# Transformer layer with state-space branch, windowed attention and gated per-layer input

A Trainium2 kernel in Tile, and a series of changes to it. Each change is traced through the code, then its result is given.

The kernel keeps activations transposed, with channels on partitions and 1024 tokens along the free dimension, and runs each product with a weight block as three F32R matmuls over high and low parts of both operands. Weight blocks stream through `w_st`, are split by `split_to`, and feed PSUM banks of the tags `mm` and `aux`. The state-space branch handles eight chunks of four groups: it stages inputs and outputs in the DRAM tiles `u_dr` and `y_dr`, builds tables per chunk, rotates the state, scans it and rotates it back. The attention branch handles eight blocks of 128 queries, each against its own key block and, after the first, the previous one, and `w_out`, a second norm and a gated projection finish the layer. SBUF tiles share slots by tag (`t16`, `t4`, `tr`, `tab`, `u` and others), and Tile derives the waits for a tile's data from the accesses to tiles.

## The inputs

The reference program's inputs, by name, type and shape:

~~~text
x: float32 [1, 1024, 1024]
p: float32 [1, 1, 1024, 256]
pre_norm_g: float32 [1, 1024]
w_in: float32 [1, 1024, 2304]
ssm_lam_re: float32 [1, 32, 64]
ssm_lam_im: float32 [1, 32, 64]
ssm_log_step: float32 [1, 32]
ssm_b_re: float32 [1, 32, 64, 16]
ssm_b_im: float32 [1, 32, 64, 16]
ssm_c_re: float32 [1, 32, 16, 64]
ssm_c_im: float32 [1, 32, 16, 64]
ssm_d: float32 [1, 512]
ssm_w_glu: float32 [1, 512, 512]
ssm_b_glu: float32 [1, 512]
attn_sinks: float32 [1, 8]
w_out: float32 [1, 1024, 1024]
post_norm_g: float32 [1, 1024]
pl_w_proj: float32 [1, 256, 1024]
pl_w_gate: float32 [1, 1024, 1024]
pl_b_gate: float32 [1, 1024]
~~~

## The kernel

This version passes the check below.

~~~python
import math
from contextlib import ExitStack
import numpy as np
import concourse.bass as bass
import concourse.tile as tile
from concourse import mybir
from concourse.masks import make_identity
F32 = mybir.dt.float32
F32R = mybir.dt.float32r
I32 = mybir.dt.int32
AF = mybir.ActivationFunctionType
ALU = mybir.AluOpType
AX = mybir.AxisListType
PSUM = bass.MemoryType.PSUM
DRAM = bass.MemoryType.DRAM
P = 128
D = 1024
T = 1024
KT = D // P
HALF = 512
G = 32
N = 64
PC = 16
CH = 8
NC = T // CH
EPS = 1e-6
HEADS = 8
NB = T // P
WB = 3
TR = 10
T4 = 4
MAGIC = 1.5 * 2.0**23
TWO_PI = 2.0 * math.pi
def _split_const(value, bits):
    m, e = math.frexp(value)
    return math.ldexp(math.floor(math.ldexp(m, bits)), e - bits)
PI_1 = _split_const(TWO_PI, 9)
PI_2 = _split_const(TWO_PI - PI_1, 11)
PI_3 = TWO_PI - PI_1 - PI_2
LN2_1 = _split_const(math.log(2.0), 11)
LN2_2 = math.log(2.0) - LN2_1
def layer_kernel(
    tc, xT, pT, w_in, w_glu, w_out, w_gate, w_proj, vecs, sinks,
    lam_re, lam_im, log_step, bc, ssm_d, out,
):
    nc = tc.nc
    V, S, Q, PE = nc.vector, nc.scalar, nc.gpsimd, nc.tensor
    with ExitStack() as top:
        cp = top.enter_context(tc.tile_pool(name="const", bufs=1))
        mp = top.enter_context(tc.tile_pool(name="main", bufs=1))
        pp = top.enter_context(tc.tile_pool(name="psum", bufs=4, space=PSUM))
        dp = top.enter_context(tc.tile_pool(name="scratch", bufs=1, space=DRAM))
        ident = cp.tile([P, P], F32, name="ident")
        make_identity(nc, ident)
        vec = cp.tile([P, 28], F32, name="vec")
        nc.scalar.dma_start(out=vec, in_=vecs)
        g_pre, g_post = vec[:, 0:8], vec[:, 8:16]
        hb_gate = cp.tile([P, 8], F32, name="hb_gate")
        hb_glu = cp.tile([P, 4], F32, name="hb_glu")
        def t16(shape, dt, name):
            return mp.tile(shape, dt, name=name, tag="t16", bufs=7)
        def t4(shape, dt, name):
            return mp.tile(shape, dt, name=name, tag="t4", bufs=T4)
        def t2(shape, dt, name, tag, bufs):
            return mp.tile(shape, dt, name=name, tag=tag, bufs=bufs)
        def bank(tag, shape=(P, 512)):
            return pp.tile(list(shape), F32, name="ps_" + tag, tag=tag)
        def split_to(hi, lo, t, eng=None):
            S.activation(hi, t, AF.Copy)
            (eng or V).tensor_tensor(out=lo, in0=t, in1=hi.bitcast(F32), op=ALU.subtract)
        def load_part(hi, lo, src, ks, eng=None):
            st = t2([P, ks.stop - ks.start, P], F32, "w_st", "w_st", 2)
            nc.sync.dma_start(out=st, in_=src[:, ks])
            split_to(hi, lo, st, eng)
        def load_split(src, kt, eng=None):
            w = []
            for k in range(0, kt, 4):
                n = min(4, kt - k)
                hi = t2([P, n, P], F32R, "w_hi", "w_hi", WB)
                lo = t2([P, n, P], F32R, "w_lo", "w_lo", WB)
                load_part(hi, lo, src, slice(k, k + n), eng)
                w.append((hi, lo))
            return w
        def product(ps, w, act, ks, first=True, last=True):
            ah, al = act
            for n, (kw, ka) in enumerate(ks):
                wh, wl = (t[:, kw % 4, :] for t in w[kw // 4])
                f, l = first and n == 0, last and n == len(ks) - 1
                for h, o in enumerate(ps):
                    PE.matmul(o, lhsT=wh, rhs=ah(ka, h), start=f, stop=False)
                for h, o in enumerate(ps):
                    PE.matmul(o, lhsT=wh, rhs=al(ka, h), start=False, stop=False)
                for h, o in enumerate(ps):
                    PE.matmul(o, lhsT=wl, rhs=ah(ka, h), start=False, stop=l)
        def by_half(tiles, n=4):
            return lambda k, h: tiles[k // n][:, k % n, h * HALF : (h + 1) * HALF]
        def row_rstd(sumsq, name):
            ps = bank("aux")
            for t in range(8):
                PE.matmul(ps[:, t : t + 1], lhsT=sumsq[:, t * P : (t + 1) * P],
                          rhs=ones_col, start=True, stop=True)
            v = cp.tile([P, 8], F32, name=name + "v")
            V.tensor_scalar(out=v, in0=ps[:, 0:8], scalar1=1.0 / D, scalar2=EPS, op0=ALU.mult, op1=ALU.add)
            sq = cp.tile([P, 8], F32, name=name + "s")
            S.activation(sq, v, AF.Sqrt)
            r = cp.tile([P, 8], F32, name=name + "r")
            V.reciprocal(out=r, in_=sq)
            e = cp.tile([P, 8], F32, name=name + "e")
            V.tensor_tensor(out=e, in0=r, in1=r, op=ALU.mult)
            V.tensor_tensor(out=e, in0=e, in1=v, op=ALU.mult)
            V.tensor_scalar(out=e, in0=e, scalar1=-0.5, scalar2=1.5, op0=ALU.mult, op1=ALU.add)
            V.tensor_tensor(out=r, in0=r, in1=e, op=ALU.mult)
            rb = t4([P, T], F32, name + "b")
            for h in range(2):
                pb = bank("aux")
                for t in range(4):
                    PE.matmul(pb[:, t * P : (t + 1) * P],
                              lhsT=r[:, 4 * h + t : 4 * h + t + 1].broadcast_to([P, P]),
                              rhs=ident, start=True, stop=True)
                S.copy(out=rb[:, h * HALF : (h + 1) * HALF], in_=pb)
            return rb
        ones_col = cp.tile([P, 1], F32, name="ones_col")
        V.memset(ones_col, 1.0)
        V.tensor_scalar(out=hb_gate, in0=vec[:, 16:24], scalar1=0.5, scalar2=None, op0=ALU.mult)
        V.tensor_scalar(out=hb_glu, in0=vec[:, 24:28], scalar1=0.5, scalar2=None, op0=ALU.mult)
        x_hi = [t16([P, 4, T], F32R, f"x_hi{i}") for i in range(2)]
        x_lo = [t16([P, 4, T], F32R, f"x_lo{i}") for i in range(2)]
        xact = (by_half(x_hi), by_half(x_lo))
        x_st = t16([P, 4, T], F32, "x_st")
        x_sq = t16([P, 4, T], F32, "x_sq")
        sumsq = x_sq[:, 0, :]
        def load_x(k):
            st = x_st[:, k % 4, :]
            nc.sync.dma_start(out=st, in_=xT[k * P : (k + 1) * P, :])
            hi, lo = x_hi[k // 4][:, k % 4, :], x_lo[k // 4][:, k % 4, :]
            S.activation(hi, st, AF.Copy, scale=g_pre[:, k : k + 1])
            V.scalar_tensor_tensor(out=lo, in0=st, scalar=g_pre[:, k : k + 1],
                                   in1=hi.bitcast(F32), op0=ALU.mult, op1=ALU.subtract)
            if k == 0:
                S.activation(sumsq, st, AF.Square)
            else:
                sq = x_sq[:, 1 + k % 3, :]
                S.activation(sq, st, AF.Square)
                Q.tensor_tensor(out=sumsq, in0=sumsq, in1=sq, op=ALU.add)
        u_dr = [dp.tile([P, CH, NC], F32, name=f"u_dr{c}") for c in range(4)]
        y_dr = [dp.tile([P, CH, NC], F32, name=f"y_dr{c}") for c in range(4)]
        z_dr = [dp.tile([P, CH, NC], F32, name=f"z_dr{c}") for c in range(4)]
        def evac_u(c, ps):
            u_sb = t4([P, CH, NC], F32, "u_sb")
            for h, o in enumerate(ps):
                V.tensor_tensor(
                    out=u_sb[:, :, h * 64 : (h + 1) * 64].rearrange("p j c -> p c j"),
                    in0=o.rearrange("p (c j) -> p c j", j=CH),
                    in1=rstd[:, h * HALF : (h + 1) * HALF].rearrange("p (c j) -> p c j", j=CH),
                    op=ALU.mult)
            nc.sync.dma_start(out=u_dr[c], in_=u_sb)
        def psum_pair(tag="mm"):
            return [bank(tag) for _ in range(2)]
        w012 = []
        for i in range(2):
            w012.append([(t2([P, 4, P], F32R, "w_hi", "w_hi", WB), t2([P, 4, P], F32R, "w_lo", "w_lo", WB)) for _ in range(2)])
        w2 = t16([P, 2, KT, P], F32R, "w_2")
        w012.append([(w2[:, 0, 4 * i : 4 * i + 4], w2[:, 1, 4 * i : 4 * i + 4]) for i in range(2)])
        ps012 = [psum_pair(), psum_pair(), psum_pair("aux")]
        load_x(0)
        for half in range(2):
            for i in range(3):
                load_part(*w012[i][half], w_in[i], slice(4 * half, 4 * half + 4))
            if half == 0:
                load_x(1)
                load_x(2)
        for k in range(3, KT):
            load_x(k)
        for k in range(KT):
            if k == KT - 1:
                rstd = row_rstd(sumsq, "pre")
            for i in range(3):
                product(ps012[i], w012[i], xact, [(k, k)], first=k == 0, last=k == KT - 1)
        for i in range(3):
            evac_u(i, ps012[i])
        def project(m):
            w = load_split(w_in[m], KT)
            ps = psum_pair()
            product(ps, w, xact, [(k, k) for k in range(KT)])
            return ps
        carved = []
        def small(shape, name):
            n = math.prod(shape[1:])
            if not carved or carved[1] + n > 512:
                carved[:] = [t2([P, 512], F32, "setup", "tr", TR), 0]
            t = carved[0][:, carved[1] : carved[1] + n]
            carved[1] += n
            return t if len(shape) == 2 else t.rearrange("p (a b) -> p a b", b=shape[2])
        def kept(shape, name):
            return cp.tile(shape, F32, name=name)
        sgn = cp.tile([P, 1], F32, name="sgn")
        V.memset(sgn[0:64], -1.0)
        V.memset(sgn[64:128], 1.0)
        lam = small([P, 2, G], "lam")
        lst = small([P, G], "lst")
        for h in range(2):
            r = slice(64 * h, 64 * h + 64)
            nc.scalar.dma_start(out=lam[r, 0, :], in_=lam_re)
            nc.scalar.dma_start(out=lam[r, 1, :], in_=lam_im)
        nc.scalar.dma_start(out=lst, in_=log_step.broadcast_to([P, G]))
        ddt = cp.tile([P, G], F32, name="ddt")
        V.memset(ddt, 0.0)
        nc.scalar.dma_start(out=ddt[0:PC], in_=ssm_d)
        def ts(o, i, s1, s2=None, op0=ALU.mult, op1=ALU.add):
            if s2 is None:
                V.tensor_scalar(out=o, in0=i, scalar1=s1, scalar2=None, op0=op0)
            else:
                V.tensor_scalar(out=o, in0=i, scalar1=s1, scalar2=s2, op0=op0, op1=op1)
        def tt(o, a, b, op, eng=None):
            (eng or V).tensor_tensor(out=o, in0=a, in1=b, op=op)
        def stt(o, a, s, b, op0, op1):
            V.scalar_tensor_tensor(out=o, in0=a, scalar=s, in1=b, op0=op0, op1=op1)
        def exp_exact(x, n, name, minus_one=None):
            ts(x, x, -87.0, 88.0, ALU.max, ALU.min)
            t = small([P, n], name + "t")
            kf = small([P, n], name + "k")
            ts(t, x, 1.0 / math.log(2.0), MAGIC + 127.0)
            ts(kf, t, -(MAGIC + 127.0), None, ALU.add)
            V.tensor_scalar(out=t.bitcast(I32), in0=t.bitcast(I32), scalar1=23, scalar2=None,
                            op0=ALU.logical_shift_left)
            stt(x, kf, -LN2_1, x, ALU.mult, ALU.add)
            stt(x, kf, -LN2_2, x, ALU.mult, ALU.add)
            p = kf
            ts(p, x, 1.0 / 5040.0)
            for d in (720.0, 120.0, 24.0, 6.0, 2.0, 1.0):
                stt(p, p, 1.0 / d, x, ALU.add, ALU.mult)
            e = small([P, n], name + "e")
            stt(e, p, 1.0, t, ALU.add, ALU.mult)
            if minus_one is not None:
                tt(p, p, t, ALU.mult)
                stt(minus_one, t, -1.0, p, ALU.add, ALU.add)
            return e
        step = exp_exact(lst, G, "st")
        ab = small([P, 2, G], "ab")
        tt(ab, lam, step.unsqueeze(1).broadcast_to([P, 2, G]), ALU.mult)
        ea = small([P, 2, G], "ea")
        ts(ea[:, 0, :], ab[:, 0, :], 1.0)
        ts(ea[:, 1, :], ab[:, 0, :], float(CH))
        em1 = small([P, 2 * G], "em1")
        ee = exp_exact(ea.rearrange("p a g -> p (a g)"), 2 * G, "ex", em1)
        r8 = kept([P, G], "r8")
        V.tensor_copy(out=r8, in_=ee[:, G : 2 * G])
        NA = 8
        ang = small([P, NA, G], "ang")
        ts(ang[:, 0, :], ab[:, 1, :], 1.0)
        for j in range(NA - 1):
            ts(ang[:, 1 + j, :], ab[:, 1, :], float(CH * 2**j))
        rot = small([P, NA, G], "rot")
        ts(rot, ang, 1.0 / TWO_PI, MAGIC)
        ts(rot, rot, -MAGIC, None, ALU.add)
        for c in (PI_1, PI_2, PI_3):
            stt(ang, rot, -c, ang, ALU.mult, ALU.add)
        ts(ang, ang, -3.1415925, 3.1415925, ALU.max, ALU.min)
        sn = small([P, NA, G], "sn")
        S.activation(sn, ang, AF.Sin)
        cm = rot
        S.activation(cm, ang, AF.Sin, scale=0.5)
        tt(cm, cm, cm, ALU.mult)
        ts(cm, cm, -2.0)
        cs = small([P, NA, G], "cs")
        ts(cs, cm, 1.0, None, ALU.add)
        L_re = kept([P, 9, G], "L_re")
        L_im = kept([P, 9, G], "L_im")
        V.memset(L_re[:, 0, :], 1.0)
        V.memset(L_im[:, 0, :], 0.0)
        tt(L_re[:, 1, :], ee[:, 0:G], cs[:, 0, :], ALU.mult)
        tt(L_im[:, 1, :], ee[:, 0:G], sn[:, 0, :], ALU.mult)
        f1 = small([P, G], "f1")
        f2 = small([P, G], "f2")
        co_re = small([P, G], "co_re")
        co_im = small([P, G], "co_im")
        num = small([P, G], "num")
        den = small([P, G], "den")
        tt(num, em1[:, 0:G], cs[:, 0, :], ALU.mult)
        tt(num, num, cm[:, 0, :], ALU.add)
        tt(den, lam[:, 0, :], lam[:, 0, :], ALU.mult)
        tt(f1, lam[:, 1, :], lam[:, 1, :], ALU.mult)
        tt(den, den, f1, ALU.add)
        V.reciprocal(out=den, in_=den)
        tt(f1, num, lam[:, 0, :], ALU.mult)
        tt(f2, L_im[:, 1, :], lam[:, 1, :], ALU.mult)
        tt(co_re, f1, f2, ALU.add)
        tt(co_re, co_re, den, ALU.mult)
        tt(f1, L_im[:, 1, :], lam[:, 0, :], ALU.mult)
        tt(f2, num, lam[:, 1, :], ALU.mult)
        tt(co_im, f1, f2, ALU.subtract)
        tt(co_im, co_im, den, ALU.mult)
        def cmul(o_re, o_im, a_re, a_im, b_re_, b_im_, shape, name, eng=None):
            n = math.prod(shape[1:])
            def temp():
                return t2([P, n], F32, name, "tab", 8).rearrange("p (a b) -> p a b", b=shape[2])
            t1, t2_, t3, t4_ = temp(), temp(), temp(), temp()
            tt(t1, a_re, b_re_, ALU.mult, eng)
            tt(t2_, a_im, b_im_, ALU.mult, eng)
            tt(t3, a_re, b_im_, ALU.mult, eng)
            tt(t4_, a_im, b_re_, ALU.mult, eng)
            tt(o_re, t1, t2_, ALU.subtract, eng)
            tt(o_im, t3, t4_, ALU.add, eng)
        def powers(lo, n, by):
            def b(t):
                return t[:, by : by + 1, :].broadcast_to([P, n, G])
            cmul(L_re[:, by + lo : by + lo + n, :], L_im[:, by + lo : by + lo + n, :],
                 L_re[:, lo : lo + n, :], L_im[:, lo : lo + n, :], b(L_re), b(L_im), [P, n, G], f"L{by}")
        powers(1, 1, 1)
        powers(1, 2, 2)
        powers(1, 4, 4)
        LB_re = kept([P, CH, G], "LB_re")
        LB_im = kept([P, CH, G], "LB_im")
        cmul(LB_re, LB_im, L_re[:, 0:CH, :], L_im[:, 0:CH, :],
             co_re.unsqueeze(1).broadcast_to([P, CH, G]), co_im.unsqueeze(1).broadcast_to([P, CH, G]),
             [P, CH, G], "LB")
        ts(LB_im, LB_im, sgn[:, 0:1])
        nsn = sn
        V.tensor_scalar(out=nsn, in0=sn, scalar1=sgn[:, 0:1], scalar2=-1.0, op0=ALU.mult, op1=ALU.mult)
        e0 = [kept([P, G, 16], "e0r"), kept([P, G, 16], "e0i")]
        e1 = [kept([P, G, 8], "e1r"), kept([P, G, 8], "e1i")]
        for e, base, levels in ((e0, 1, 4), (e1, 5, 3)):
            Q.memset(e[0][:, :, 0:1], 1.0)
            Q.memset(e[1][:, :, 0:1], 0.0)
            Q.tensor_copy(out=e[0][:, :, 1], in_=cs[:, base, :])
            Q.tensor_copy(out=e[1][:, :, 1], in_=nsn[:, base, :])
            for l in range(1, levels):
                n = 2**l
                w_re = cs[:, base + l, :].unsqueeze(2).broadcast_to([P, G, n])
                w_im = nsn[:, base + l, :].unsqueeze(2).broadcast_to([P, G, n])
                cmul(e[0][:, :, n : 2 * n], e[1][:, :, n : 2 * n], e[0][:, :, 0:n], e[1][:, :, 0:n],
                     w_re, w_im, [P, G, n], f"e{base}_{l}", Q)
        GB = 4
        WID = GB * NC
        def big(name, tag="tr"):
            return t2([P, WID], F32, name, tag, TR if tag == "tr" else 8)
        t_dr = dp.tile([240, 8, GB * PC], F32, name="t_dr")
        zero = t2([P, 8, GB * PC], F32, "zero", "tr", TR)
        V.memset(zero, 0.0)
        nc.sync.dma_start(out=t_dr[0:112], in_=zero[0:112])
        def tables(c):
            gs = slice(c * GB, (c + 1) * GB)
            def kt(L, lo):
                return L[:, lo : lo + CH, gs].rearrange("p k g -> p g k").unsqueeze(3).broadcast_to([P, GB, CH, PC])
            coef = t2([P, GB, 4, PC], F32, "coef", "coef", 2)
            nc.sync.dma_start(out=coef, in_=bc[:, gs])
            Q.tensor_scalar(out=coef[64:128, :, 2, :], in0=coef[64:128, :, 2, :], scalar1=-1.0, scalar2=None, op0=ALU.mult)
            def pb(n):
                return coef[:, :, n, :].unsqueeze(2).broadcast_to([P, GB, CH, PC])
            def view(t):
                return t.rearrange("p (g k q) -> p g k q", k=CH, q=PC)
            t1, mt = big("ta"), big("mt")
            tt(view(t1), kt(LB_re, 0), pb(0), ALU.mult)
            tt(view(mt), kt(LB_im, 0), pb(1), ALU.mult)
            tt(mt, mt, t1, ALU.add)
            t2_, qt = big("t2"), big("qt", "tab")
            tt(view(t2_), kt(L_re, 1), pb(2), ALU.mult)
            tt(view(qt), kt(L_im, 1), pb(3), ALU.mult)
            tt(qt, t2_, qt, ALU.subtract)
            m = big("m")
            ps = bank("aux")
            for g in range(GB):
                PE.transpose(ps[:, g * P : (g + 1) * P], mt[:, g * P : (g + 1) * P], ident)
            S.copy(out=m, in_=ps)
            ps = bank("aux")
            for g in range(GB):
                PE.matmul(ps[:, g * PC : (g + 1) * PC], lhsT=mt[:, g * P : (g + 1) * P],
                          rhs=coef[:, g, 2, :], start=True, stop=True)
            t7 = t2([P, GB, PC], F32, "t7", "t7", 2)
            tt(t7, ident[:, 0:PC].unsqueeze(1).broadcast_to([P, GB, PC]),
               ddt[:, gs].unsqueeze(2).broadcast_to([P, GB, PC]), ALU.mult)
            tt(t7, t7, ps[:, 0 : GB * PC].rearrange("p (g q) -> p g q", q=PC), ALU.add)
            nc.sync.dma_start(out=t_dr[112:240, c], in_=t7.rearrange("p g q -> p (g q)"))
            tp = big("tp")
            tpv = tp.rearrange("p (k e) -> p k e", k=CH)
            for i in range(CH):
                nc.sync.dma_start(out=tpv[:, i], in_=t_dr[PC * i : PC * i + P, c])
            tz = big("tz", "tab")
            S.copy(out=view(tz), in_=tp.rearrange("p (k g q) -> p g k q", k=CH, q=PC))
            co, si = big("co", "tab"), big("si", "tab")
            def ev(t):
                return t.rearrange("p (g a b) -> p g a b", a=8, b=16)
            def a_(t):
                return t[:, gs, :].unsqueeze(3).broadcast_to([P, GB, 8, 16])
            def b_(t):
                return t[:, gs, :].unsqueeze(2).broadcast_to([P, GB, 8, 16])
            t3 = big("t3")
            tt(ev(t3), a_(e1[1]), b_(e0[1]), ALU.mult)
            tt(ev(co), a_(e1[0]), b_(e0[0]), ALU.mult)
            tt(co, co, t3, ALU.subtract)
            t4_ = big("t4")
            tt(ev(t4_), a_(e1[0]), b_(e0[1]), ALU.mult)
            tt(ev(si), a_(e1[1]), b_(e0[0]), ALU.mult)
            tt(si, si, t4_, ALU.add)
            return m, qt, tz, co, si
        def swapped(src):
            dst = big("sw")
            nc.sync.dma_start(out=dst[0:64], in_=src[64:128])
            nc.sync.dma_start(out=dst[64:128], in_=src[0:64])
            return dst
        def state_space(c):
            U = t2([P, GB, NC], F32, "U", "u", 2)
            ur = u_dr[c // 2][(c % 2) * 64 : (c % 2) * 64 + 64].rearrange("(g q) j c -> q g j c", q=PC)
            for k in range(CH):
                nc.sync.dma_start(out=U[k * PC : (k + 1) * PC], in_=ur[:, :, CH - 1 - k, :])
            m, qt, tz, co, si = tables(c)
            w = big("w")
            ps = bank("aux")
            for g in range(GB):
                PE.matmul(ps[:, g * NC : (g + 1) * NC], lhsT=m[:, g * P : (g + 1) * P], rhs=U[:, g, :],
                          start=True, stop=True)
            S.copy(out=w, in_=ps)
            w2 = swapped(w)
            tt(w2, w2, si, ALU.mult)
            tt(w, w, co, ALU.mult)
            tt(w, w, w2, ALU.add)
            s = big("s")
            for g in range(GB):
                V.tensor_tensor_scan(out=s[:, g * NC : (g + 1) * NC],
                                     data0=r8[:, c * GB + g : c * GB + g + 1].broadcast_to([P, NC]),
                                     data1=w[:, g * NC : (g + 1) * NC], initial=0.0, op0=ALU.mult, op1=ALU.add)
            s2 = swapped(s)
            tt(s2, s2, si, ALU.mult)
            tt(s, s, co, ALU.mult)
            tt(s, s, s2, ALU.subtract)
            y = t2([P, GB, NC], F32, "y", "tr", TR)
            ps = bank("aux")
            for g in range(GB):
                PE.matmul(ps[:, g * NC : (g + 1) * NC], lhsT=tz[:, g * P : (g + 1) * P], rhs=U[:, g, :],
                          start=True, stop=False)
                PE.matmul(ps[:, g * NC + 1 : (g + 1) * NC], lhsT=qt[:, g * P : (g + 1) * P],
                          rhs=s[:, g * NC : (g + 1) * NC - 1], start=False, stop=True)
            S.activation(y, ps.rearrange("p (g c) -> p g c", c=NC), AF.Gelu_apprx_tanh)
            nc.sync.dma_start(out=y_dr[c // 2][:, (c % 2) * 4 : (c % 2) * 4 + 4, :], in_=y)
        def scaled(ps, t, scale=1.0):
            for h, o in enumerate(ps):
                hs = slice(h * HALF, (h + 1) * HALF)
                V.scalar_tensor_tensor(out=t[:, hs], in0=o, scalar=scale, in1=rstd[:, hs], op0=ALU.mult, op1=ALU.mult)
            return t
        def project_k():
            lo = t4([P, T], F32R, "k_lo")
            t = lo.bitcast(F32)
            scaled(project(8), t)
            hi = t4([P, T], F32R, "k_hi")
            split_to(hi, lo, t)
            for kv in range(2):
                for half in range(2):
                    nc.sync.dma_start(out=kk_hi[64 * half : 64 * half + 64, kv, :].bitcast(F32), in_=hi[64 * kv : 64 * kv + 64].bitcast(F32))
                    nc.sync.dma_start(out=kk_lo[64 * half : 64 * half + 64, kv, :].bitcast(F32), in_=lo[64 * kv : 64 * kv + 64].bitcast(F32))
        def project_v():
            vt = scaled(project(9), t4([P, T], F32, "v_f"))
            for half in range(2):
                ps = bank("aux")
                for b in range(4):
                    PE.transpose(ps[:, b * P : (b + 1) * P], vt[:, (4 * half + b) * P : (4 * half + b + 1) * P], ident)
                split_to(v_hi[:, 4 * half : 4 * half + 4, :].rearrange("p b c -> p (b c)"),
                         v_lo[:, 4 * half : 4 * half + 4, :].rearrange("p b c -> p (b c)"), ps)
        def project_q(m):
            ps = project(14 + m)
            for h, o in enumerate(ps):
                hs = slice(h * HALF, (h + 1) * HALF)
                V.tensor_tensor(out=q_f[:, m, hs], in0=o, in1=rstd[:, hs], op=ALU.mult)
        def project_z_attn(m):
            t = scaled(project(10 + m), t4([P, T], F32, "z_half"), 0.5)
            z = z_att[:, m, :]
            S.activation(z, t, AF.Tanh)
            V.scalar_tensor_tensor(out=z, in0=z, scalar=1.0, in1=t, op0=ALU.add, op1=ALU.mult)
        def project_z_ssm(m):
            t = t4([P, CH, NC], F32, "z_half")
            for h, o in enumerate(project(4 + m)):
                hs = slice(h * HALF, (h + 1) * HALF)
                V.scalar_tensor_tensor(out=t[:, :, h * 64 : (h + 1) * 64].rearrange("p i c -> p c i"),
                                       in0=o.rearrange("p (c i) -> p c i", i=CH), scalar=0.5,
                                       in1=rstd[:, hs].rearrange("p (c i) -> p c i", i=CH), op0=ALU.mult, op1=ALU.mult)
            z = t4([P, CH, NC], F32, "z_tanh")
            S.activation(z, t, AF.Tanh)
            V.scalar_tensor_tensor(out=z, in0=z, scalar=1.0, in1=t, op0=ALU.add, op1=ALU.mult)
            nc.sync.dma_start(out=z_dr[m], in_=z)
        kk = t16([P, 2, 2, T], F32R, "kk")
        kk_hi, kk_lo = kk[:, 0], kk[:, 1]
        v_hi = cp.tile([P, NB, P], F32R, name="v_hi")
        v_lo = cp.tile([P, NB, P], F32R, name="v_lo")
        q_f = t16([P, 4, T], F32, "q_f")
        z_att = t16([P, 4, T], F32, "z_att")
        evac_u(3, project(3))
        project_k()
        state_space(0)
        project_v()
        rest = [(project_q, 0), (project_q, 1), (project_q, 2), (project_q, 3),
                (project_z_attn, 0), (project_z_attn, 1), (project_z_attn, 2), (project_z_attn, 3)]
        for c in range(1, 8):
            state_space(c)
            f, m = rest.pop(0)
            f(m)
        for f, m in rest:
            f(m)
        own = cp.tile([P, P], I32, name="own")
        Q.memset(own, 1)
        Q.affine_select(out=own, in_=own, compare_op=ALU.is_ge, fill=0, base=0, pattern=[[-1, P]], channel_multiplier=1)
        dist, near = (t2([P, P], F32, "dist", "tr", TR) for _ in range(2))
        Q.iota(dist, pattern=[[-1, P]], base=P, channel_multiplier=1, allow_small_or_imprecise_dtypes=True)
        Q.iota(near, pattern=[[-1, P]], base=0, channel_multiplier=1, allow_small_or_imprecise_dtypes=True)
        V.copy_predicated(out=dist, mask=own, data=near)
        bias = [t2([P, 4, P], F32, "bias", "tab", 8) for _ in range(2)]
        for h in range(HEADS):
            V.tensor_scalar(out=bias[h // 4][:, h % 4, :], in0=dist, scalar1=-8.0 * 2.0 ** (-(h + 1)), scalar2=None, op0=ALU.mult)
        sink = cp.tile([P, HEADS], F32, name="sink")
        nc.sync.dma_start(out=sink, in_=sinks.broadcast_to([P, HEADS]))
        def queries(b):
            qs = slice(b * P, (b + 1) * P)
            hi = t2([P, 4, P], F32R, "bq_hi", "u", 2)
            lo = t2([P, 4, P], F32R, "bq_lo", "u", 2)
            split_to(hi, lo, q_f[:, :, qs], Q)
            st = [t2([P, 4, P], F32R, "bq", "tab", 8) for _ in range(2)]
            for kv in range(2):
                rows, other = slice(64 * kv, 64 * kv + 64), slice(64 - 64 * kv, 128 - 64 * kv)
                nc.sync.dma_start(out=st[kv][rows].bitcast(F32), in_=hi[rows].bitcast(F32))
                nc.sync.dma_start(out=st[kv][other].bitcast(F32), in_=lo[rows].bitcast(F32))
            return st
        def stat(name):
            return t2([P, 4], F32, name, "stat", 12)
        def attention(b):
            qs = slice(b * P, (b + 1) * P)
            k0 = max(b - 1, 0) * P
            wk = b * P + P - k0
            bq = queries(b)
            pv = psum_pair()
            for kv in range(2):
                sc = t2([P, 4, P], F32, "sc", "tr", TR)
                mx = stat("mx")
                for pr in range(2):
                    ps = bank("aux", (P, 2, 2 * P))
                    for i in range(2):
                        o, l = ps[:, i, 0:wk], bq[kv][:, 2 * pr + i, :]
                        PE.matmul(o, lhsT=l, rhs=kk_hi[:, kv, k0 : k0 + wk], start=True, stop=False)
                        PE.matmul(o, lhsT=l, rhs=kk_lo[:, kv, k0 : k0 + wk], start=False, stop=True)
                    two = sc[:, 2 * pr : 2 * pr + 2, :]
                    S.copy(out=two, in_=ps[:, :, 0:P])
                    if b:
                        V.copy_predicated(out=two, mask=own.unsqueeze(1).broadcast_to([P, 2, P]), data=ps[:, :, P : 2 * P])
                if b == 0:
                    Q.affine_select(out=sc, in_=sc, compare_op=ALU.is_ge, fill=-1e30, base=0,
                                    pattern=[[0, 4], [-1, P]], channel_multiplier=1)
                for m in range(4):
                    h = 4 * kv + m
                    V.tensor_tensor_reduce(out=sc[:, m, :], in0=sc[:, m, :], in1=bias[kv][:, m, :], scale=0.125,
                                           scalar=sink[:, h : h + 1], op0=ALU.add, op1=ALU.max, accum_out=mx[:, m : m + 1])
                V.tensor_scalar(out=mx, in0=mx, scalar1=-1.0, scalar2=None, op0=ALU.mult)
                es = stat("es")
                V.tensor_tensor(out=es, in0=sink[:, 4 * kv : 4 * kv + 4], in1=mx, op=ALU.add)
                S.activation(es, es, AF.Exp)
                sm = stat("sm")
                for m in range(4):
                    S.activation(sc[:, m, :], sc[:, m, :], AF.Exp, bias=mx[:, m : m + 1], accum_out=sm[:, m : m + 1])
                V.tensor_tensor(out=sm, in0=sm, in1=es, op=ALU.add)
                V.reciprocal(out=sm, in_=sm)
                for m in range(4):
                    V.tensor_scalar(out=sc[:, m, :], in0=sc[:, m, :], scalar1=sm[:, m : m + 1], scalar2=None, op0=ALU.mult)
                pt = bank("aux")
                for m in range(4):
                    PE.transpose(pt[:, m * P : (m + 1) * P], sc[:, m, :], ident)
                both = [t2([P, 4, P], F32R, n, "tr", TR) for n in ("p_hi", "p_lo")]
                split_to(both[0], both[1], pt.rearrange("p (m q) -> p m q", m=4))
                parts = []
                for j in range(0 if b else 1, 2):
                    part = both
                    if b:
                        part = [t2([P, 4, P], F32R, n, "tr", TR) for n in ("pj_hi", "pj_lo")]
                        for o, i in zip(part, both):
                            Q.affine_select(out=o, in_=i, compare_op=ALU.is_ge if j else ALU.is_gt, fill=0.0, base=0,
                                            pattern=[[0, 4], [1 if j else -1, P]], channel_multiplier=-1 if j else 1)
                    parts.append((b - 1 + j, [t.rearrange("p m q -> p (m q)") for t in part]))
                for n, (kb, (hi, lo)) in enumerate(parts):
                    f, l = n == 0, n == len(parts) - 1
                    PE.matmul(pv[kv], lhsT=v_hi[:, kb, :], rhs=hi, start=f, stop=False)
                    PE.matmul(pv[kv], lhsT=v_hi[:, kb, :], rhs=lo, start=False, stop=False)
                    PE.matmul(pv[kv], lhsT=v_lo[:, kb, :], rhs=hi, start=False, stop=l)
            for kv in range(2):
                rows = slice(64 * kv, 64 * kv + 64)
                V.tensor_tensor(out=q_f[rows, :, qs], in0=pv[kv][rows].rearrange("p (m t) -> p m t", m=4),
                                in1=z_att[rows, :, qs], op=ALU.mult)
        HC = CH // 2
        def load_g(hf):
            g = t16([P, 2, 4, HALF], F32R, "g")
            f = t16([P, 8, HALF], F32, "g_f")
            for c in range(4):
                t = f[:, c, :].rearrange("p (i c) -> p i c", i=HC)
                yr = y_dr[c].rearrange("(i q) g c -> q i g c", q=PC)
                for n in range(8):
                    nc.sync.dma_start(out=t[n * PC : (n + 1) * PC], in_=yr[:, HC * hf : HC * hf + HC, n, :])
                split_to(g[:, 0, c, :], g[:, 1, c, :], f[:, c, :], Q)
            return g, f
        def glu(hf, m, g, f):
            ((wh, wl),) = load_split(w_glu[m], 4, Q)
            z, th = f[:, 4 + m % 2, :], f[:, 6 + m % 2, :]
            nc.sync.dma_start(out=z.rearrange("p (i c) -> p i c", i=HC), in_=z_dr[m][:, HC * hf : HC * hf + HC, :])
            ps = bank("mm")
            for k in range(4):
                PE.matmul(ps, lhsT=wh[:, k, :], rhs=g[:, 0, k, :], start=k == 0, stop=False)
                PE.matmul(ps, lhsT=wh[:, k, :], rhs=g[:, 1, k, :], start=False, stop=False)
                PE.matmul(ps, lhsT=wl[:, k, :], rhs=g[:, 0, k, :], start=False, stop=k == 3)
            S.activation(th, ps, AF.Tanh, bias=hb_glu[:, m : m + 1], scale=0.5)
            V.scalar_tensor_tensor(out=th, in0=th, scalar=1.0, in1=f[:, m, :], op0=ALU.add, op1=ALU.mult)
            V.scalar_tensor_tensor(out=th, in0=th, scalar=0.5, in1=z, op0=ALU.mult, op1=ALU.mult)
            def half(t):
                return t[:, m, :].rearrange("p (c i) -> p i c", i=CH)[:, HC * hf : HC * hf + HC, :]
            split_to(half(m_hi), half(m_lo), th.rearrange("p (i c) -> p i c", i=HC), Q)
        for b in range(4):
            attention(b)
            project_z_ssm(b)
        m_hi = t16([P, 4, T], F32R, "m_hi")
        m_lo = t16([P, 4, T], F32R, "m_lo")
        for b in range(4, NB):
            if b % 2 == 0:
                g = load_g(b // 2 - 2)
            attention(b)
            for m in range(2):
                glu(b // 2 - 2, 2 * (b % 2) + m, *g)
        a_hi = t16([P, 4, T], F32R, "a_hi")
        a_lo = t16([P, 4, T], F32R, "a_lo")
        for m in range(4):
            split_to(a_hi[:, m, :], a_lo[:, m, :], q_f[:, m, :])
        mixed = [t16([P, 4, T], F32, f"mixed{i}") for i in range(2)]
        pls = []
        def per_layer(m):
            w = load_split(w_proj[m], 2)
            ps = psum_pair("aux" if m % 2 else "mm")
            product(ps, w, (by_half([pt[:, 0]]), by_half([pt[:, 1]])), [(0, 0), (1, 1)])
            for o in ps:
                t = t2([P, HALF], F32, "pls", *(("tab", 8), ("u", 2), ("tr", TR))[(len(pls) >= 8) + (len(pls) >= 10)])
                S.copy(out=t, in_=o)
                pls.append(t)
        sumsq = t4([P, T], F32, "sumsq2")
        mact = (by_half([m_hi, a_hi]), by_half([m_lo, a_lo]))
        for m in range(KT):
            w = load_split(w_out[m], KT)
            ps = psum_pair("aux" if m % 2 else "mm")
            product(ps, w, mact, [(k, k) for k in range(KT)])
            sq = sumsq if m == 0 else t4([P, T], F32, "sq2")
            for h, o in enumerate(ps):
                hs = slice(h * HALF, (h + 1) * HALF)
                S.activation(sq[:, hs], o, AF.Square)
                V.tensor_scalar(out=mixed[m // 4][:, m % 4, hs], in0=o, scalar1=g_post[:, m : m + 1], scalar2=None, op0=ALU.mult)
            if m > 0:
                Q.tensor_tensor(out=sumsq, in0=sumsq, in1=sq, op=ALU.add)
        rstd2 = row_rstd(sumsq, "post")
        pt = t16([P, 2, 2, T], F32R, "pt")
        for k in range(2):
            t = t4([P, T], F32, "p_st")
            nc.sync.dma_start(out=t, in_=pT[k * P : (k + 1) * P, :])
            split_to(pt[:, 0, k, :], pt[:, 1, k, :], t)
        for m in range(KT):
            per_layer(m)
        h_hi = [t16([P, 4, T], F32R, f"h_hi{i}") for i in range(2)]
        h_lo = [t16([P, 4, T], F32R, f"h_lo{i}") for i in range(2)]
        hact = (by_half(h_hi), by_half(h_lo))
        def make_h(k):
            x2 = t4([P, T], F32, "x2")
            nc.sync.dma_start(out=x2, in_=xT[k * P : (k + 1) * P, :])
            hk = mixed[k // 4][:, k % 4, :]
            V.tensor_tensor(out=hk, in0=hk, in1=rstd2, op=ALU.mult)
            Q.tensor_tensor(out=hk, in0=hk, in1=x2, op=ALU.add)
            split_to(h_hi[k // 4][:, k % 4, :], h_lo[k // 4][:, k % 4, :], hk)
        def finish(m, ps):
            for h, o in enumerate(ps):
                hs = slice(h * HALF, (h + 1) * HALF)
                t = t2([P, HALF], F32, "o_t", "tr", TR)
                S.activation(t, o, AF.Tanh, bias=hb_gate[:, m : m + 1], scale=0.5)
                V.scalar_tensor_tensor(out=t, in0=t, scalar=1.0, in1=pls[2 * m + h], op0=ALU.add, op1=ALU.mult)
                V.scalar_tensor_tensor(out=t, in0=t, scalar=0.5, in1=mixed[m // 4][:, m % 4, hs], op0=ALU.mult, op1=ALU.add)
                nc.sync.dma_start(out=out[m * P : (m + 1) * P, hs], in_=t)
        w_first = [load_split(w_gate[m], KT) for m in range(2)]
        ps_first = [psum_pair("mm") for m in range(2)]
        for k in range(KT):
            make_h(k)
            for i in range(2):
                product(ps_first[i], w_first[i], hact, [(k, k)], first=k == 0, last=k == KT - 1)
        for i in range(2):
            finish(i, ps_first[i])
        for m in range(2, KT):
            w = load_split(w_gate[m], KT)
            ps = psum_pair("mm" if m % 2 else "aux")
            product(ps, w, hact, [(k, k) for k in range(KT)])
            finish(m, ps)
def _blocks(w, kt):
    k, m = w.shape
    return np.ascontiguousarray(w.reshape(kt, P, m // P, P).transpose(2, 1, 0, 3))
def _pairs(a, axis):
    a = np.moveaxis(a, axis, 0)
    a = a.reshape((2, 4, 64) + a.shape[1:]).swapaxes(0, 1).reshape(a.shape)
    return np.moveaxis(a, 0, axis)
def kernel(x, p, pre_norm_g, w_in, ssm_lam_re, ssm_lam_im, ssm_log_step, ssm_b_re, ssm_b_im,
           ssm_c_re, ssm_c_im, ssm_d, ssm_w_glu, ssm_b_glu, attn_sinks, w_out, post_norm_g,
           pl_w_proj, pl_w_gate, pl_b_gate):
    import concourse.bacc as bacc
    from concourse.bass_utils import run_bass_kernel_spmd as run
    def c(a):
        return np.ascontiguousarray(a)
    x, p, w_in = np.asarray(x), np.asarray(p), np.asarray(w_in)[0]
    u, zs, q, k, v, za = np.split(w_in, [512, 1024, 1536, 1664, 1792], axis=1)
    w_in = np.concatenate([u, zs, k, v, _pairs(za, 1), _pairs(q, 1)], axis=1)
    wo = np.asarray(w_out)[0]
    wo = np.concatenate([wo[:512], _pairs(wo[512:], 0)], axis=0)
    def cols(a):
        return np.asarray(a)[0].reshape(-1, P).T
    b_re, b_im = (np.asarray(a)[0].transpose(1, 0, 2) for a in (ssm_b_re, ssm_b_im))
    c_re, c_im = (np.asarray(a)[0].transpose(2, 0, 1) for a in (ssm_c_re, ssm_c_im))
    ins = {
        "xT": c(x[0].T), "pT": c(p[0, 0].T),
        "w_in": _blocks(w_in, 8), "w_glu": _blocks(np.asarray(ssm_w_glu)[0], 4),
        "w_out": _blocks(wo, 8), "w_gate": _blocks(np.asarray(pl_w_gate)[0], 8),
        "w_proj": _blocks(np.asarray(pl_w_proj)[0], 2),
        "vecs": c(np.concatenate([cols(pre_norm_g), cols(post_norm_g), cols(pl_b_gate), cols(ssm_b_glu)], axis=1)),
        "sinks": c(np.asarray(attn_sinks)),
        "lam_re": c(np.asarray(ssm_lam_re)[0].T), "lam_im": c(np.asarray(ssm_lam_im)[0].T),
        "log_step": c(np.asarray(ssm_log_step)),
        "bc": c(np.stack([np.concatenate(t, axis=0) for t in ((b_re, b_im), (b_im, b_re), (c_re, c_im), (c_im, c_re))], axis=2)),
        "ssm_d": c(np.asarray(ssm_d)[0].reshape(G, PC).T),
    }
    nc = bacc.Bacc("TRN2", target_bir_lowering=False, num_devices=1)
    args = [nc.dram_tensor("in_" + n, a.shape, mybir.dt.from_np(a.dtype), kind="ExternalInput").ap() for n, a in ins.items()]
    out = nc.dram_tensor("out_T", (D, T), F32, kind="ExternalOutput").ap()
    with tile.TileContext(nc, schedule_with_timeline_sim=True) as tc:
        layer_kernel(tc, *args, out)
    r = run(nc, [{"in_" + n: a for n, a in ins.items()}], core_ids=[0])
    return c(r.results[0]["out_T"].T).reshape(1, T, D)
~~~

## The check

Each version is built for the chip and then run in the instruction-level simulator with its race detector on. The run must end, and the outputs must be finite and agree with the reference within bounds. A version can fail by a data race (a PSUM bank conflict among them), a semaphore race, a deadlock, NaN or inf, wrong values, a read of memory that it has not written, or a refusal by the build. The simulator fills memory that was never written with NaN and refuses most reads of bytes that still belong to an earlier tile. Tile gives a tile its slot at its first write; tiles of one tag take their slots in the order in which the code first writes them, while other ready work may be reordered; a deadlock over slots is found when the kernel is built.

## Change 1, to the kernel above

~~~diff
--- before.py
+++ after.py
@@ -409,7 +409,7 @@
             for g in range(GB):
                 PE.matmul(ps[:, g * NC : (g + 1) * NC], lhsT=m[:, g * P : (g + 1) * P], rhs=U[:, g, :],
                           start=True, stop=True)
-            S.copy(out=w, in_=ps)
+            gate = S.copy(out=w, in_=ps).ins
             w2 = swapped(w)
             tt(w2, w2, si, ALU.mult)
             tt(w, w, co, ALU.mult)
@@ -431,7 +431,7 @@
                 PE.matmul(ps[:, g * NC + 1 : (g + 1) * NC], lhsT=qt[:, g * P : (g + 1) * P],
                           rhs=s[:, g * NC : (g + 1) * NC - 1], start=False, stop=True)
             S.activation(y, ps.rearrange("p (g c) -> p g c", c=NC), AF.Gelu_apprx_tanh)
-            nc.sync.dma_start(out=y_dr[c // 2][:, (c % 2) * 4 : (c % 2) * 4 + 4, :], in_=y)
+            nc.sync.dma_start(out=y_dr[c // 2][(c % 2) * 64 : (c % 2) * 64 + 64].rearrange("(g q) i c -> (q i) g c", q=PC), in_=y)
         def scaled(ps, t, scale=1.0):
             for h, o in enumerate(ps):
                 hs = slice(h * HALF, (h + 1) * HALF)
~~~

The change binds the instruction of the copy into `w` to the name `gate`, and makes the store of `y` address `y_dr` as `(q i) g c` over 64 rows instead of all rows and four middle indices. Two things are to be checked: whether the row order of the new `y_dr` view matches the partition order of `y`, and whether `load_g` reads each element of `y_dr` where the store puts it.

The partitions of `y` come from the columns of `tz` and `qt`, which `view` lays out as `"p (g k q) -> p g k q"` with `q=PC`. Partition 16·i + q of `y` therefore holds output step i of channel q. The new view is `"(g q) i c -> (q i) g c"`, whose row p is channel p // 8, step p % 8. Partition 17 of group 0 is step 1, channel 1, and it is stored in row 2, middle index 1, the place of channel 2. The two orders differ.

`load_g` still opens `y_dr[c].rearrange("(i q) g c -> q i g c", q=PC)` and indexes the middle dimension with the group `n`. For group 0, step 1, channel 1 it reads row 17, middle index 0. For chunk 0 the store put there group 1, view row 8, which is partition 8 of `y`: step 0, channel 8. The read is misplaced as well.

Two chunks fill all 128 rows of each `y_dr` tile, so every byte read was written and finite. `gate` has no reader. The GLU receives permuted steps, channels and groups, and the output has wrong values.

Verdict: it gives wrong values.

Result: the version gave wrong values.

~~~text
output 0 (1, 1024, 1024): relative error 8.555e-01 (under 2e-2 is asked for); farthest at (0, 902, 127): 3.2505345344543457 for -4.323147296905518
~~~

## Change 2, to the kernel above

~~~diff
--- before.py
+++ after.py
@@ -26,9 +26,8 @@
 EPS = 1e-6
 HEADS = 8
 NB = T // P
-WB = 3
+WB = 4
 TR = 10
-T4 = 4
 MAGIC = 1.5 * 2.0**23
 TWO_PI = 2.0 * math.pi
 def _split_const(value, bits):
@@ -60,7 +59,7 @@
         def t16(shape, dt, name):
             return mp.tile(shape, dt, name=name, tag="t16", bufs=7)
         def t4(shape, dt, name):
-            return mp.tile(shape, dt, name=name, tag="t4", bufs=T4)
+            return mp.tile(shape, dt, name=name, tag="t4", bufs=3)
         def t2(shape, dt, name, tag, bufs):
             return mp.tile(shape, dt, name=name, tag=tag, bufs=bufs)
         def bank(tag, shape=(P, 512)):
~~~

The change raises `WB` from 3 to 4, removes `T4`, and gives the tag `t4` three slots instead of four. Two things are to be checked: whether the `w_hi` and `w_lo` pools with four slots fit in SBUF beside the other pools, and whether no point of the kernel needs more than three live `t4` tiles, `rstd` with `k_lo` and `k_hi` in `project_k` included.

A `w_hi` or `w_lo` tile is `[P, 4, P]` of four-byte elements, 2 KiB per partition, so one more slot of each adds 4 KiB. A `t4` tile is `[P, T]`, 4 KiB, and one slot goes. `main` then holds 112 KiB of `t16`, 12 of `t4`, 16 of weight parts, 4 of `w_st`, 20 of `tr`, 16 of `tab`, 4 of `u` and under 3 of `coef`, `t7` and `stat`: the same 187 KiB as before. With about 20 KiB in `const` this stays under the 208 KiB that the Trainium skill's page "SBUF — State Buffer" calls usable.

`rstd` holds one `t4` slot until the last `project_z_ssm`. Beside it `evac_u`, `project_v` and `project_z_attn` need one tile each. `project_k` needs two, since `t = lo.bitcast(F32)` keeps the product in `k_lo`, and `project_z_ssm` needs `z_half` and `z_tanh`. Afterwards come `sumsq2` with an `sq2`, then `rstd2` with a `p_st` or an `x2`. The need never exceeds three, and a reader that writes a later `t4` tile, such as the `Tanh` from `z_half` into `z_tanh`, finds that tile counted among the three.

Verdict: it passes the check.

Result: the version passed the check.

## Change 3, to the kernel above

~~~diff
--- before.py
+++ after.py
@@ -627,7 +627,7 @@
             ps = psum_pair("aux" if m % 2 else "mm")
             product(ps, w, (by_half([pt[:, 0]]), by_half([pt[:, 1]])), [(0, 0), (1, 1)])
             for o in ps:
-                t = t2([P, HALF], F32, "pls", *(("tab", 8), ("u", 2), ("tr", TR))[(len(pls) >= 8) + (len(pls) >= 10)])
+                t = t2([P, HALF], F32, "pls", "tr" if len(pls) < 10 else "tab", TR if len(pls) < 10 else 8)
                 S.copy(out=t, in_=o)
                 pls.append(t)
         sumsq = t4([P, T], F32, "sumsq2")
~~~

The change places the first ten `pls` tiles under the tag `tr` and the last six under `tab`, instead of eight under `tab`, two under `u` and six under `tr`. Two things are to be checked: whether the six `tab` slots are released by their earlier tiles before `per_layer` writes them, and whether `finish` can obtain a `tr` slot for `o_t` while the `pls` tiles are live.

The last `tab` tiles written before `per_layer` are the two `bias` tiles and the `bq` pairs from `queries`. `bias` is last read by `V.tensor_tensor_reduce` in `attention(7)`, and `bq` by the score matmuls there. Neither depends on anything that `per_layer` writes. All eight `tab` slots come free, and `pls[10]` to `pls[15]` take six of them.

`tr` has `TR = 10` slots. Once attention's tiles are released, `pls[0]` to `pls[9]` take all ten. Each `pls` tile has one reader, the line of `finish` with `in1=pls[2 * m + h]`. `finish(0, ...)` first writes a new `o_t`, also under `tr`, with `S.activation(t, o, AF.Tanh, ...)`, and that write waits for a slot.

The earliest slot to return is that of `pls[0]`, and its reader takes `in0=t`, the `o_t` that has no slot. `pls[1]` to `pls[9]` are read only after later `o_t` tiles, which are first written behind this one. Ten of ten slots wait on the eleventh tile, so the circle is closed. The four `mm` banks of `ps_first` stay held too, and the kernel deadlocks.

Verdict: it deadlocks.

Result: the version deadlocked.

~~~text
DeadlockException: Deadlock detected!
Tile o_t_4640 (needed by I-4641, InstActivation from kernel.py::668) is waiting for a slot of tag 'tr' of pool 'main' (bufs=10); all of that tag's slots are held by pls_4292, pls_4294, pls_4316, pls_4318, pls_4340, pls_4342, pls_4364, pls_4366, pls_4388, pls_4390.
Tile ps_mm_4744 (needed by I-4746, InstMatmult from kernel.py::90) is waiting for a slot of tag 'mm' of pool 'psum' (bufs=4); all of that tag's slots are held by ps_mm_4492, ps_mm_4493, ps_mm_4494, ps_mm_4495.
Tile w_hi_4882 (needed by I-4886, InstActivation from kernel.py::69) is waiting for a slot of tag 'w_hi' (without tag= or offset=, a tile's tag is its name) of pool 'main' (bufs=3); all of that tag's slots are held by w_hi_4732, w_hi_4738, w_hi_4876.
[cut]
~~~

## Change 4, on top of change 2

~~~diff
--- before.py
+++ after.py
@@ -431,23 +431,26 @@
                           rhs=s[:, g * NC : (g + 1) * NC - 1], start=False, stop=True)
             S.activation(y, ps.rearrange("p (g c) -> p g c", c=NC), AF.Gelu_apprx_tanh)
             nc.sync.dma_start(out=y_dr[c // 2][:, (c % 2) * 4 : (c % 2) * 4 + 4, :], in_=y)
-        def scaled(ps, t, scale=1.0):
+        def scaled(ps, name, scale=None):
+            t = t4([P, T], F32, name)
             for h, o in enumerate(ps):
                 hs = slice(h * HALF, (h + 1) * HALF)
-                V.scalar_tensor_tensor(out=t[:, hs], in0=o, scalar=scale, in1=rstd[:, hs], op0=ALU.mult, op1=ALU.mult)
+                if scale is None:
+                    V.tensor_tensor(out=t[:, hs], in0=o, in1=rstd[:, hs], op=ALU.mult)
+                else:
+                    V.scalar_tensor_tensor(out=t[:, hs], in0=o, scalar=scale, in1=rstd[:, hs], op0=ALU.mult, op1=ALU.mult)
             return t
         def project_k():
+            t = scaled(project(8), "k_f")
+            hi = t4([P, T], F32R, "k_hi")
             lo = t4([P, T], F32R, "k_lo")
-            t = lo.bitcast(F32)
-            scaled(project(8), t)
-            hi = t4([P, T], F32R, "k_hi")
             split_to(hi, lo, t)
             for kv in range(2):
                 for half in range(2):
                     nc.sync.dma_start(out=kk_hi[64 * half : 64 * half + 64, kv, :].bitcast(F32), in_=hi[64 * kv : 64 * kv + 64].bitcast(F32))
                     nc.sync.dma_start(out=kk_lo[64 * half : 64 * half + 64, kv, :].bitcast(F32), in_=lo[64 * kv : 64 * kv + 64].bitcast(F32))
         def project_v():
-            vt = scaled(project(9), t4([P, T], F32, "v_f"))
+            vt = scaled(project(9), "v_f")
             for half in range(2):
                 ps = bank("aux")
                 for b in range(4):
@@ -460,7 +463,7 @@
                 hs = slice(h * HALF, (h + 1) * HALF)
                 V.tensor_tensor(out=q_f[:, m, hs], in0=o, in1=rstd[:, hs], op=ALU.mult)
         def project_z_attn(m):
-            t = scaled(project(10 + m), t4([P, T], F32, "z_half"), 0.5)
+            t = scaled(project(10 + m), "z_half", 0.5)
             z = z_att[:, m, :]
             S.activation(z, t, AF.Tanh)
             V.scalar_tensor_tensor(out=z, in0=z, scalar=1.0, in1=t, op0=ALU.add, op1=ALU.mult)
~~~

The change makes `scaled` allocate its own `t4` tile and use `tensor_tensor` when no scale is given, and gives `project_k` a separate `k_f` tile beside `k_hi` and `k_lo`. Two things are to be checked: whether every caller of `scaled` gets the same product as before, and whether the `t4` slots suffice for `rstd`, `k_f`, `k_hi` and `k_lo` until `split_to` has finished.

`scaled` has three callers. `project_k` and `project_v` pass no scale and now run `tensor_tensor` with `op=ALU.mult`, which gives `o` times `rstd`; the earlier form multiplied by 1.0 first, which changes no value. `project_z_attn` passes 0.5 and keeps `scalar_tensor_tensor`. Every caller gets the same product.

The version it starts from gives `t4` three slots. `rstd` holds one, because `project_v`, `project_q`, `project_z_attn` and `project_z_ssm` still read it. The `u_sb` tiles leave after their stores. `scaled` then writes `k_f` into the second slot, and `S.activation(hi, t, AF.Copy)` in `split_to` writes `k_hi` into the third. The subtraction that follows writes `k_lo`, a fourth tile, and waits.

`k_f` is released only after that subtraction reads it as `in0=t`. `k_hi` is read by the same subtraction as `in1`. `rstd` is released only after `project_z_ssm`, which writes its products into `z_half`, a `t4` tile first written behind `k_lo`. All three holders wait for the tile that waits for them, so the kernel deadlocks.

Verdict: it deadlocks.

Result: the version deadlocked.

~~~text
DeadlockException: Deadlock detected!
Tile coef_1212 (needed by I-1213, InstDMACopy from kernel.py::345) is waiting for a slot of tag 'coef' (without tag= or offset=, a tile's tag is its name) of pool 'main' (bufs=2); all of that tag's slots are held by coef_1053, coef_894.
Tile k_lo_700 (needed by I-702, InstTensorTensor from kernel.py::69) is waiting for a slot of tag 't4' of pool 'main' (bufs=3); all of that tag's slots are held by k_f_696, k_hi_699, preb_321.
Tile t7_1237 (needed by I-1238, InstTensorTensor from kernel.py::214) is waiting for a slot of tag 't7' (without tag= or offset=, a tile's tag is its name) of pool 'main' (bufs=2); all of that tag's slots are held by t7_1078, t7_919.
[cut]
~~~

## Change 5, to the kernel above

~~~diff
--- before.py
+++ after.py
@@ -391,18 +391,18 @@
             t4_ = big("t4")
             tt(ev(t4_), a_(e1[0]), b_(e0[1]), ALU.mult)
             tt(ev(si), a_(e1[1]), b_(e0[0]), ALU.mult)
-            tt(si, si, t4_, ALU.add)
+            table_done = V.tensor_tensor(out=si, in0=si, in1=t4_, op=ALU.add).ins
             return m, qt, tz, co, si
         def swapped(src):
             dst = big("sw")
             nc.sync.dma_start(out=dst[0:64], in_=src[64:128])
             nc.sync.dma_start(out=dst[64:128], in_=src[0:64])
             return dst
+        gate = None
         def state_space(c):
+            nonlocal gate
             U = t2([P, GB, NC], F32, "U", "u", 2)
-            ur = u_dr[c // 2][(c % 2) * 64 : (c % 2) * 64 + 64].rearrange("(g q) j c -> q g j c", q=PC)
-            for k in range(CH):
-                nc.sync.dma_start(out=U[k * PC : (k + 1) * PC], in_=ur[:, :, CH - 1 - k, :])
+            nc.sync.dma_start(out=U, in_=u_dr[c // 2][(c % 2) * 64 : (c % 2) * 64 + 64].rearrange("(g q) j c -> (q j) g c", q=PC))
             m, qt, tz, co, si = tables(c)
             w = big("w")
             ps = bank("aux")
~~~

The change replaces the eight loads of `U` by one load through a `(q j) g c` view of `u_dr`, and adds the names `table_done` and `gate`. Two things are to be checked: whether the `u_dr` view has the shape of `U` and is legal as one DMA source, and whether each partition of `U` holds the channel and step for which that row of `m` and `tz` is built.

The slice of `u_dr` has 64 rows, which `"(g q) j c -> (q j) g c"` splits into 4 groups of 16 channels, with 8 steps and 128 columns. The result is 128 by 4 by 128, the shape of `U`. In DRAM a channel step is 1024 elements and a step of `j` is 128, so `(q j)` is one dimension of stride 128 and count 128. On the SBUF side dim 0 of `U` is the partition. The single load is legal and writes every element of `U`.

The rows of `m` are the columns of `mt` after `PE.transpose`, laid out by `view` as k, then q: row 16·k + q carries power k of `L` for channel q. An input at step j needs power 7 − j, so that row needs step 7 − k. `tz` uses the same rows, since `t_dr[PC * i : PC * i + P, c]` moves by 16 rows per step.

The new load puts channel p // 8, step p % 8, in partition p. Row 17 stands for channel 1, step 6, and now meets channel 2, step 1. Both contractions pair inputs with foreign coefficients, and the output has wrong values.

Verdict: it gives wrong values.

Result: the version gave wrong values.

~~~text
output 0 (1, 1024, 1024): relative error 8.283e-01 (under 2e-2 is asked for); farthest at (0, 983, 147): 3.923595666885376 for -2.6049399375915527
~~~

## Change 6, to the kernel above

~~~diff
--- before.py
+++ after.py
@@ -60,7 +60,7 @@
         def t16(shape, dt, name):
             return mp.tile(shape, dt, name=name, tag="t16", bufs=7)
         def t4(shape, dt, name):
-            return mp.tile(shape, dt, name=name, tag="t4", bufs=T4)
+            return mp.tile(shape, dt, name=name, tag="t4", bufs=3)
         def t2(shape, dt, name, tag, bufs):
             return mp.tile(shape, dt, name=name, tag=tag, bufs=bufs)
         def bank(tag, shape=(P, 512)):
~~~

The change gives the tag `t4` three slots instead of the four set by `T4`, and leaves `WB` at 3. Two things are to be checked: whether `project_k` can hold `k_lo` and `k_hi` in `t4` while `rstd` stays live, and whether `row_rstd` can obtain a `t4` slot for its second result while `sumsq2` and the `sq2` tiles are in use.

Before `project_k` the tag `t4` has served `rstd` and four `u_sb` tiles, each `u_sb` read only by its store to `u_dr[c]`. `project_k` writes the product into `k_lo` through `t = lo.bitcast(F32)`, `split_to` writes `k_hi`, and the subtraction writes `k_lo` in place. With `rstd` that is three tiles in three slots. Eight DMAs then copy them into `kk`, the eighth `t16` tile, which takes a slot left by `x_st`, `x_sq` or `w_2`, all finished before. Both `t4` slots return.

`project_z_ssm` also fits, with `z_half` and `z_tanh` beside `rstd`, and its last call ends the use of `rstd`. In the `w_out` loop `sumsq2` holds one slot, and the seven `sq2` tiles pass through the other two, each freed by the `Q.tensor_tensor` that adds it to `sumsq`.

`row_rstd` writes its `rb` only after its matmuls have read `sumsq`, hence after all seven additions. By then no `sq2` is live and `rb` has a slot. `p_st` and `x2` follow beside `rstd2`, with two slots to share.

Verdict: it passes the check.

Result: the version passed the check.
